# A change to a kernel

A Trainium2 kernel in Tile for eight cores. Each change is traced through the code before it is run; then its result is given, and at the end why.

## The inputs

From the reference program:

~~~python
D_MODEL = 1024
BATCH = 1
SEQ = 4096
DEPTH = 1
D_MIX = D_MODEL
D_ATTN = D_MIX // 2
D_POOL = D_MIX - D_ATTN
HEAD_DIM = 64
N_Q_HEADS = D_ATTN // HEAD_DIM
N_KV_HEADS = 2
Q_PER_KV = N_Q_HEADS // N_KV_HEADS
D_KV = N_KV_HEADS * HEAD_DIM
WINDOW = 128
BLOCK = 128
N_BUCKETS = 32
MAX_DISTANCE = 128
POOL_WINDOWS = (2, 4, 8, 16)
N_POOL_GROUPS = len(POOL_WINDOWS)
POOL_GROUP = D_POOL // N_POOL_GROUPS
D_IN = 2 * D_ATTN + 2 * D_KV + 2 * D_POOL
EPS = 1e-6
NEG = -1e30
kernel_name = "hymba_bidir_swa_pool_hybrid"
_drawn_inputs = setup_float32
def setup_float32(seed: int = 0) -> dict:
    key = jax.random.key(0)
    ks = jax.random.split(key, 10)
    f32 = jnp.float32
    x = jax.random.normal(ks[0], (BATCH, SEQ, D_MODEL), f32)
    pre_norm_g = 1.0 + 0.05 * jax.random.normal(ks[1], (DEPTH, D_MODEL), f32)
    w_in = jax.random.normal(ks[2], (DEPTH, D_MODEL, D_IN), f32) * D_MODEL ** -0.5
    rel_bias = 0.5 * jax.random.normal(ks[3], (N_BUCKETS, N_Q_HEADS), f32)
    attn_sink = 0.5 * jax.random.normal(ks[4], (DEPTH, N_Q_HEADS), f32)
    pool_w = jax.random.normal(ks[5], (DEPTH, N_POOL_GROUPS, POOL_GROUP, POOL_GROUP), f32) * POOL_GROUP ** -0.5
    pool_scale = 1.0 + 0.1 * jax.random.normal(ks[6], (DEPTH, D_POOL), f32)
    w_out = jax.random.normal(ks[7], (DEPTH, D_MIX, D_MODEL), f32) * D_MIX ** -0.5
    post_norm_g = 1.0 + 0.05 * jax.random.normal(ks[8], (DEPTH, D_MODEL), f32)
    return {"x": x, "pre_norm_g": pre_norm_g, "w_in": w_in, "rel_bias": rel_bias,
            "attn_sink": attn_sink, "pool_w": pool_w, "pool_scale": pool_scale,
            "w_out": w_out, "post_norm_g": post_norm_g}
def setup_float32(seed=0):
    import zlib
    import numpy as np
    out = dict(_drawn_inputs(seed))
    spreads = {}
    factors = {'attn_sink': 8.0}
    for name, (base, spread) in spreads.items():
        noise = np.random.default_rng([zlib.crc32(name.encode()), seed]).standard_normal(out[name].shape)
        drawn = base * np.exp(spread * noise) if base else spread * noise
        out[name] = __import__('jax').numpy.asarray(drawn.astype(out[name].dtype))
    for name, factor in factors.items():
        out[name] = (out[name] * factor).astype(out[name].dtype)
    return out
def setup_inputs():
    return {k: jnp.asarray(v).astype(jnp.bfloat16) for k, v in setup_float32(0).items()}
~~~

## The kernel

This version passes the check below.

~~~python
import numpy as np
import ml_dtypes
from concourse import mybir, bass
from concourse.libnrt import logical_to_physical_core_id, PhysicalAddress, get_dma_mask_from_physical
BF = mybir.dt.bfloat16
F32 = mybir.dt.float32
AF = mybir.ActivationFunctionType
OP = mybir.AluOpType
NB = 4
NEG = -1e30
SEQ = 4096
EPS = 1e-6
def input_shard_spec():
    return {"x": (None, ("core_a", "core_b", "hbm"), None)}
def core_of(arm, r):
    phys = logical_to_physical_core_id(arm.logical - arm.logical % 8 + r, arm.node_id_4)
    return PhysicalAddress.from_phys(phys, node_id=arm.node_id_4)
def bucket(rel):
    n = abs(rel)
    r = 16 if rel > 0 else 0
    if n < 8:
        return r + n
    k = 0
    while n * n >= 64 * 2 ** (k + 1):
        k += 1
    return r + min(8 + k, 15)
def bucket_table():
    t = np.zeros((33, 512), np.float32)
    for i in range(512):
        rel = i - 255
        if abs(rel) <= 128:
            t[bucket(rel), i] = 1.0
        else:
            t[32, i] = NEG
    return t.astype(ml_dtypes.bfloat16)
def pool_coef(t, s, w):
    left = w // 2
    right = w - 1 - left
    lo, hi = max(t - left, 0), min(t + right + 1, SEQ)
    c = 1.0 / (hi - lo) if lo <= s < hi else 0.0
    return 0.5 * (c - (1.0 if s == t else 0.0))
def pool_tables():
    ws = (2, 4, 8, 16)
    W = 4 * 16
    mid = np.zeros((128, 4, 144), np.float32)
    for g, w in enumerate(ws):
        base = 1024
        for s in range(128):
            for t in range(128):
                mid[s, g, t] = pool_coef(base + t, base + s, w)
            for t in range(8):
                mid[s, g, 128 + t] = pool_coef(base + t, base - 128 + s, w)
                mid[s, g, 136 + t] = pool_coef(base + 120 + t, base + 128 + s, w)
    per = np.zeros((8, 128, 4, 272), np.float32)
    for c in range(8):
        per[c, :, :, 0:128] = mid[:, :, 0:128]
        per[c, :, :, 128:256] = mid[:, :, 0:128]
        b0, b3 = c * 512, c * 512 + 384
        for g, w in enumerate(ws):
            for s in range(16):
                for t in range(16):
                    if b0 == 0:
                        per[c, s, g, t] = pool_coef(b0 + t, b0 + s, w)
                    if b3 + 128 == SEQ:
                        per[c, 112 + s, g, 128 + 112 + t] = pool_coef(b3 + 112 + t, b3 + 112 + s, w)
            for s in range(64):
                for t in range(8):
                    if b0 > 0:
                        per[c, s, g, 256 + t] = pool_coef(b0 + t, b0 - 64 + s, w)
                    if b3 + 128 < SEQ:
                        per[c, 64 + s, g, 264 + t] = pool_coef(b3 + 120 + t, b3 + 128 + s, w)
    bf = ml_dtypes.bfloat16
    return mid.reshape(128, -1).astype(bf), per.reshape(1024, -1).astype(bf)
def kernel(tc, ins, outs):
    nc = tc.nc
    PE, POOL = mybir.EngineType.PE, mybir.EngineType.Pool
    out = outs[0]
    xv = ins["x"][:].flatten_outer_dims()
    w_in = ins["w_in"][:].flatten_outer_dims().rearrange("(k p) e -> p k e", p=128)
    w_out = ins["w_out"][:].flatten_outer_dims().rearrange("(k p) e -> p k e", p=128)
    cst_np = np.zeros((128, 640), ml_dtypes.bfloat16)
    cst_np[:, 0:128] = np.eye(128)
    cst_np[0:33, 128:640] = bucket_table()
    cst_d = nc.inline_tensor(cst_np, name="cst")
    mid_np, per_np = pool_tables()
    mid_d = nc.inline_tensor(mid_np, name="poolmid")
    per_d = nc.inline_tensor(per_np, name="poolper")
    msk = np.zeros((1024, 2), np.float32)
    msk[0:128, 0] = NEG
    msk[896:1024, 1] = NEG
    msk_d = nc.inline_tensor(msk, name="edgemask")
    fdram = nc.dram_tensor("fbias", (8, 512), BF)
    with tc.tile_pool(name="base", bufs=1) as base, \
            tc.tile_pool(name="psum", bufs=1, space=bass.MemoryType.PSUM) as ps:
        def proj(shape=(128, 512), dt=F32):
            return ps.tile(list(shape), dt, tag="proj", bufs=8, name="proj")
        xo = [base.tile([128, 1024], BF, name=f"x{b}") for b in range(NB)]
        cst = base.tile([128, 640], BF, name="cst")
        gp12 = base.tile([12, 128], BF, name="gp12")
        snk = base.tile([128, 8], BF, name="snk")
        em = base.tile([128, 2], F32, name="em")
        rb = base.tile([33, 8], BF, name="rb")
        mhalf = base.tile([128, 1], F32, name="mhalf")
        nc.gpsimd.memset(mhalf[:], -0.5)
        warm = base.tile([128, 2], F32, name="warm")
        nc.scalar.activation(warm[:, 0:1], mhalf[:], AF.Exp)
        nc.gpsimd.tensor_tensor(warm[:, 1:2], warm[:, 0:1], mhalf[:], OP.pow)
        def loadx(b):
            nc.sync.dma_start(out=xo[b][:], in_=xv[b * 128:(b + 1) * 128, :])
        loadx(0)
        nc.sync.dma_start(out=rb[0:32, :], in_=ins["rel_bias"][:])
        loadx(1)
        nc.sync.dma_start(out=cst[:], in_=cst_d[:])
        nc.sync.dma_start(out=gp12[0:8, :], in_=ins["pre_norm_g"][:].flatten().rearrange("(k p) -> k p", p=128))
        nc.sync.dma_start(out=gp12[8:12, :], in_=ins["pool_scale"][:].flatten().rearrange("(k p) -> k p", p=128))
        nc.sync.dma_start(out=snk[:], in_=ins["attn_sink"][:].flatten_outer_dims().broadcast_to([128, 8]))
        loadx(2)
        loadx(3)
        idn, bt = cst[:, 0:128], cst[0:33, 128:640]
        nc.gpsimd.memset(rb[32:33, :], 1.0)
        KV = base.tile([128, 6, 640], BF, name="KV")
        QT = base.tile([128, 4, NB, 128], BF, name="QT")
        U = [base.tile([128, 512], BF, name=f"U{j}") for j in range(5)]
        sga = base.tile([128, 4, 512], BF, name="sga")
        sgp = base.tile([128, 4, 512], BF, name="sgp")
        aT = base.tile([128, 4, 512], BF, name="aT")
        pT = base.tile([128, 4, 512], BF, name="pT")
        wo = base.tile([128, 8, 1024], BF, name="wo")
        gpo = base.tile([128, 1024], BF, name="gpo")
        bias = [base.tile([128, 8, 384], BF, name=f"bias{i}") for i in range(3)]
        pmid = base.tile([128, 4, 144], BF, name="pmid")
        pper = base.tile([128, 4, 272], BF, name="pper")
        pw = base.tile([128, 4, 128], BF, name="pw")
        gT = base.tile([128, 12], F32, name="gT")
        snkn = base.tile([128, 8], F32, name="snkn")
        ys = [base.tile([128, 1024], BF, name=f"y{b}") for b in range(NB)]
        sbh = [base.tile([128, 388], F32, name=f"sb{h}") for h in range(8)]
        zz = base.tile([128, 512], BF, name="zz")
        syn = base.tile([128, 8, 8], BF, name="syn")
        nc.vector.memset(zz[:], 0.0)
        nc.vector.memset(KV[:].rearrange("p j c -> p (j c)"), 0.0)
        nc.vector.memset(U[4][:], 0.0)
        with tc.tile_pool(name="win", bufs=1) as wp:
            W = wp.tile([128, 8, 2304], BF, name="W")
            xT = wp.tile([128, 8, 512], BF, name="xT")
            def loadw(lo, hi):
                nc.sync.dma_start(out=W[:, :, lo:hi], in_=w_in[:, :, lo:hi])
            loadw(512, 768)
            def inproj(dst, lo):
                for k in range(8):
                    nc.tensor.matmul(dst[:], lhsT=W[:, k, lo:lo + 128], rhs=xT[:, k, :], start=k == 0, stop=k == 7)
            def rows(dst, b, lo, n):
                for k in range(8):
                    nc.tensor.matmul(dst, lhsT=xT[:, k, b * 128:(b + 1) * 128], rhs=W[:, k, lo:lo + n], start=k == 0, stop=k == 7)
            def silu(dst, p):
                th = base.tile([128, 512], F32, tag="th", bufs=2, name="th")
                nc.scalar.activation(th[:], p[:], AF.Tanh, scale=0.5)
                nc.vector.scalar_tensor_tensor(dst, th[:], 1.0, p[:], OP.add, OP.mult)
            with tc.manual_schedule(engines={PE, POOL, mybir.EngineType.DVE, mybir.EngineType.Activation, mybir.EngineType.SP}):
                wps = ps.tile([128, 512], F32, tag="proj", bufs=8, name="wps")
                for i in range(8):
                    nc.tensor.matmul(wps[:], lhsT=zz[:, 0:128], rhs=zz[:], start=True, stop=True)
                tp0 = proj((128, 12), BF)
                nc.tensor.transpose(tp0[:], gp12[:], cst[0:12, 0:12])
                nc.vector.tensor_copy(gT[:], tp0[:])
                fps = proj()
                nc.tensor.matmul(fps[0:8, :], lhsT=rb[:], rhs=bt, start=True, stop=True)
                def spin(n):
                    for i in range(n):
                        nc.tensor.matmul(wps[:], lhsT=zz[:, 0:128], rhs=zz[:], start=True, stop=True)
                def stats(b):
                    ms = base.tile([128, 2], F32, tag="ms", bufs=4, name="ms")
                    sq = wp.tile([128, 1024], BF, tag="sqa", bufs=1, name="sqa")
                    nc.scalar.activation(sq[:], xo[b][:], AF.Square, scale=1.0 / 32, accum_out=ms[:, 0:1])
                    nc.gpsimd.tensor_scalar(ms[:, 1:2], ms[:, 0:1], EPS, 1.0, OP.add, OP.mult)
                    nc.gpsimd.tensor_tensor(ms[:, 1:2], ms[:, 1:2], mhalf[:], OP.pow)
                    return ms
                xss = {}
                def scale(b):
                    xss[b] = wp.tile([128, 1024], BF, tag="xs", bufs=3, name="xs")
                    nc.vector.tensor_scalar(xss[b][:], xo[b][:], ms[b][:, 1:2], None, OP.mult)
                def xpose(b):
                    if b % 2 == 0:
                        tps[b // 2] = [ps.tile([128, 4, 256], BF, tag="proj", bufs=8, name="xtp") for _ in range(2)]
                    tp = tps[b // 2]
                    for k in range(8):
                        nc.tensor.transpose(tp[k // 4][:, k % 4, (b % 2) * 128:(b % 2) * 128 + 128], xss[b][:, k * 128:(k + 1) * 128], idn)
                def evac(pr, ks, eng):
                    for k in ks:
                        dst, src_ = xT[:, k, pr * 256:(pr + 1) * 256], tps[pr][k // 4][:, k % 4, :]
                        if eng == "a":
                            nc.scalar.activation(dst, src_, AF.Copy, scale=gT[:, k:k + 1])
                        else:
                            nc.vector.tensor_scalar(dst, src_, gT[:, k:k + 1], None, OP.mult)
                def vproj(b, p):
                    rows(p[:, (b % 2) * 128:(b % 2) * 128 + 128], b, 640, 128)
                    if b % 2:
                        nc.vector.tensor_copy(KV[:, b:b + 2, 512:640], p[:, 0:256].rearrange("p (b c) -> p b c", b=2))
                def kproj(pr):
                    p = proj((128, 256))
                    for k in range(8):
                        nc.tensor.matmul(p[:], lhsT=W[:, k, 512:640], rhs=xT[:, k, pr * 256:(pr + 1) * 256], start=k == 0, stop=k == 7)
                    for kv in range(2):
                        for r in range(2):
                            c = (kv * 2 + r) * 128
                            dst = KV[64 * r:64 * r + 64, 1 + 2 * pr:3 + 2 * pr, c:c + 128]
                            srcp = p[64 * kv:64 * kv + 64, :].rearrange("p (b c) -> p b c", b=2)
                            if kv == r:
                                nc.vector.tensor_copy(dst, srcp)
                            else:
                                nc.scalar.activation(dst, srcp, AF.Copy)
                tps = {}
                ms = [stats(b) for b in range(NB)]
                scale(0)
                spin(2)
                xpose(0)
                spin(2)
                fsb = base.tile([8, 512], BF, name="fsb")
                nc.vector.tensor_copy(fsb[:], fps[0:8, :])
                fw = nc.sync.dma_start(out=fdram[:], in_=fsb[:])
                loadw(0, 512)
                src = bass.AP(fdram, 0, [[1, 128], [512, 8], [1, 384]])
                fr = nc.sync.dma_start(out=bias[1][:], in_=src)
                tc.add_manual_dep(fr.ins, fw.ins.name, mybir.DependencyInfo(mybir.DependencyClass.Sync, mybir.DependencyReason.DATA), reason="bias table")
                scale(1)
                xpose(1)
                spin(4)
                evac(0, (0, 1), "d")
                evac(0, (5, 6, 7), "a")
                scale(2)
                evac(0, (2, 3, 4), "d")
                scale(3)
                xpose(2)
                pv0 = proj((128, 256))
                vproj(0, pv0)
                vproj(1, pv0)
                xpose(3)
                nc.vector.tensor_scalar(snkn[:], snk[:], -1.0, None, OP.mult)
                evac(1, (0, 1, 2, 3), "d")
                evac(1, (4, 5, 6, 7), "a")
                kproj(0)
                pv1 = proj((128, 256))
                vproj(2, pv1)
                vproj(3, pv1)
                kproj(1)
                for h in range(8):
                    nc.vector.tensor_copy(sbh[h][:, 384:385], snkn[:, h:h + 1])
                pid = nc.sync.partition_id()
                loadw(768, 1280)
                loadw(1280, 1792)
                nc.sync.dma_start(out=em[:], in_=msk_d[:][bass.ds(pid * 128, 128), :])
                loadw(1792, 2304)
                nc.sync.dma_start(out=pmid[:], in_=mid_d[:].rearrange("p (g c) -> p g c", g=4))
                nc.sync.dma_start(out=pper[:], in_=per_d[:][bass.ds(pid * 128, 128), :].rearrange("p (g c) -> p g c", g=4))
                nc.sync.dma_start(out=pw[:], in_=ins["pool_w"][:].flatten_outer_dims().rearrange("(g c) d -> c g d", g=4))
                for i in range(2):
                    nc.sync.dma_start(out=wo[:, i * 4:(i + 1) * 4, :], in_=w_out[:, i * 4:(i + 1) * 4, :])
                nc.sync.dma_start(out=gpo[:], in_=ins["post_norm_g"][:].flatten_outer_dims().broadcast_to([128, 1024]))
            halo = [KV[:, 0, :], KV[:, 5, :]]
            def exchange(cc, sem, pairs, acq):
                for arm in tc.SwitchCoreId([POOL], n=128):
                    rank = arm.logical % 8
                    tot = 0
                    for (dr, dst, src_) in pairs:
                        if 0 <= rank + dr < 8:
                            to = core_of(arm, rank + dr)
                            cc.remote_dma(dst, src_, remote_sem=sem, pid=to.pnc, routing_id=to.rid,
                                          dma_engine_mask=get_dma_mask_from_physical(arm.pa.phys, to.phys))
                        if 0 <= rank - dr < 8:
                            fr_ = core_of(arm, rank - dr)
                            tot += get_dma_mask_from_physical(fr_.phys, arm.pa.phys).bit_count()
                    cc.wait_entry_barrier(synchronizes=acq)
                    cc.wait_inc(sem, tot, acquire=acq)
            with tc.collective(replica_groups=[list(range(8))], shared_outs=halo + [U[4][:], syn[:]], sems=3) as cc:
                exchange(cc, cc.sems[0], [(1, KV[:, 0, :], KV[:, 4, :]), (-1, KV[:, 5, :], KV[:, 1, :])], halo)
                with tc.manual_schedule(engines={PE}):
                    def qproj(j):
                        p = proj()
                        inproj(p, j * 128)
                        nc.scalar.activation(QT[:, j, :, ::-1], p[:].rearrange("p (b q) -> p b q", b=4), AF.Copy, scale=0.125)
                    qproj(0)
                    for i, lo in ((0, 0), (2, 256)):
                        nc.gpsimd.tensor_copy(bias[i][:, :, 128 - lo // 2:384 - lo // 2], bias[1][:, :, 128 - lo // 2:384 - lo // 2])
                        nc.gpsimd.tensor_scalar(bias[i][:, :, lo:lo + 128], bias[1][:, :, lo:lo + 128], em[:, i // 2:i // 2 + 1], 0.0, OP.add, OP.add)
                    def ga(j):
                        p = proj()
                        inproj(p, 768 + j * 128)
                        silu(sga[:, j, :], p)
                    def gp(j):
                        p = proj()
                        inproj(p, 1792 + j * 128)
                        silu(sgp[:, j, :], p)
                    def uproj(b):
                        p = proj()
                        rows(p[:], b, 1280, 512)
                        nc.scalar.activation(U[b][:], p[:], AF.Copy)
                    order = (1, 2, 0, 3)
                    PTs, Ps, dgs = {}, {}, {}
                    def scores(D):
                        b = order[D // 2]
                        btile = bias[0 if b == 0 else (2 if b == 3 else 1)]
                        ss = []
                        for j in (2 * (D % 2), 2 * (D % 2) + 1):
                            for r in range(2):
                                c = (j // 2 * 2 + r) * 128
                                s_ = ps.tile([128, 3, 128], F32, tag="proj", bufs=8, name="S")
                                nc.tensor.matmul(s_[:], lhsT=QT[64 * r:64 * r + 64, j, b, :], rhs=KV[64 * r:64 * r + 64, b:b + 3, c:c + 128],
                                                 start=True, stop=True)
                                ss.append((j, r, s_))
                        for p2 in range(2):
                            nm = base.tile([128, 6], F32, tag="nm", bufs=5, name="nm")
                            for j, r, s_ in ss[2 * p2:2 * p2 + 2]:
                                h = 2 * j + r
                                sb = sbh[h]
                                nc.vector.tensor_tensor_reduce(sb[:, 0:384], s_[:].rearrange("p a b -> p (a b)"), btile[:, h, :], -1.0, snkn[:, h:h + 1],
                                                               OP.add, OP.min, nm[:, r:r + 1])
                                P = base.tile([128, 388], BF, tag="P", bufs=8, name="P")
                                nc.scalar.activation(P[:, 0:385], sb[:, 0:385], AF.Exp, bias=nm[:, r:r + 1], scale=-1.0, accum_out=nm[:, 2 + r:3 + r])
                                Ps.setdefault(2 * D + j % 2, []).append(P)
                            nc.vector.reciprocal(nm[:, 4:6], nm[:, 2:4])
                            dg = base.tile([128, 2, 128], BF, tag="dg", bufs=4, name="dg")
                            for r in range(2):
                                nc.vector.tensor_scalar(dg[:, r, :], idn, nm[:, 4 + r:5 + r], 0.5, OP.mult, OP.mult)
                            dgs[2 * D + p2] = dg
                    def transposes(s):
                        b, j = order[s // 4], s % 4
                        if j == 0:
                            PTs[b] = base.tile([128, 3, 8, 128], BF, tag="PT", bufs=2, name="PT")
                        for r in range(2):
                            tps = ps.tile([128, 3, 128], F32, tag="proj", bufs=8, name="tps")
                            for kb in range(3):
                                nc.tensor.matmul(tps[:, kb, :], lhsT=Ps[s][r][:, kb * 128:(kb + 1) * 128], rhs=dgs[s][:, r, :], start=True, stop=True)
                            nc.scalar.activation(PTs[b][:, :, 2 * j + r, :], tps[:], AF.Copy)
                    def pv(b, kvs=(0, 1)):
                        o = proj((128, 4, 128))
                        for kv in kvs:
                            for kb in range(3):
                                for r in range(2):
                                    nc.tensor.matmul(o[64 * r:64 * r + 64, kv * 2:kv * 2 + 2, :],
                                                     lhsT=KV[:, b + kb, 512 + kv * 64:576 + kv * 64],
                                                     rhs=PTs[b][:, kb, kv * 4 + r:kv * 4 + 4:2, :], start=kb == 0, stop=kb == 2)
                        lo, hi = 2 * kvs[0], 2 * kvs[-1] + 2
                        nc.vector.tensor_tensor(aT[:, lo:hi, b * 128:(b + 1) * 128], o[:, lo:hi, ::-1], sga[:, lo:hi, b * 128:(b + 1) * 128], OP.mult)
                    T = transposes
                    qproj(1), qproj(2)
                    scores(0)
                    qproj(3), ga(0)
                    scores(1)
                    ga(1), T(0), ga(2), T(1)
                    scores(2)
                    ga(3), T(2), uproj(3), T(3), uproj(0)
                exchange(cc, cc.sems[1], [(1, U[4][0:64, :], U[3][64:128, :]), (-1, U[4][64:128, :], U[0][0:64, :])], [U[4][:]])
                cc.remote_dma_broadcast_einops(syn[:], zz[:, 0:8], remote_sem=cc.sems[2], repeat="R p f -> S p R f")
                cc.wait_inc(cc.sems[2], 16, acquire=[syn[:]])
            with tc.manual_schedule(engines={PE}):
                yTs = {}
                def poolA(g):
                    p = proj()
                    gs = slice(g * 128, (g + 1) * 128)
                    for b in range(NB):
                        m = pper[:, g, 0:128] if b == 0 else (pper[:, g, 128:256] if b == 3 else pmid[:, g, 0:128])
                        nc.tensor.matmul(p[:, b * 128:(b + 1) * 128], lhsT=U[b][:, gs], rhs=m, start=b == 0, stop=False)
                    for b in range(NB):
                        if b < 3:
                            nc.tensor.matmul(p[:, (b + 1) * 128:(b + 1) * 128 + 8], lhsT=U[b][:, gs], rhs=pmid[:, g, 128:136], start=False, stop=False)
                        if b > 0:
                            nc.tensor.matmul(p[:, b * 128 - 8:b * 128], lhsT=U[b][:, gs], rhs=pmid[:, g, 136:144], start=False, stop=False)
                    nc.tensor.matmul(p[:, 0:8], lhsT=U[4][:, gs], rhs=pper[:, g, 256:264], start=False, stop=False)
                    nc.tensor.matmul(p[:, 504:512], lhsT=U[4][:, gs], rhs=pper[:, g, 264:272], start=False, stop=True)
                    yT = base.tile([128, 512], BF, tag="yT", bufs=2, name="yT")
                    nc.scalar.activation(yT[:], p[:], AF.Copy)
                    yTs[g] = yT
                def poolB(g):
                    yT = yTs[g]
                    p2 = proj()
                    nc.tensor.matmul(p2[:], lhsT=pw[:, g, :], rhs=yT[:], start=True, stop=True)
                    nc.vector.scalar_tensor_tensor(pT[:, g, :], p2[:], gT[:, 8 + g:9 + g], sgp[:, g, :], OP.mult, OP.mult)
                scores(3)
                uproj(1), T(4), pv(1), uproj(2), T(5), gp(0)
                scores(4)
                gp(1), T(6), poolA(0), gp(2), T(7), poolA(1), poolB(0)
                scores(5)
                pv(2), gp(3), T(8), poolA(2), poolB(1), poolA(3), poolB(2), T(9)
                mxs, sts = {}, {}
                def outmm(b, i, es):
                    if b not in sts:
                        sts[b] = base.tile([128, 4], F32, tag="st", bufs=2, name="st")
                        mxs[b] = [None, None]
                    if mxs[b][i] is None:
                        mxs[b][i] = proj()
                    for e in es:
                        src_ = aT if e < 4 else pT
                        nc.tensor.matmul(mxs[b][i][:], lhsT=src_[:, e % 4, b * 128:(b + 1) * 128],
                                         rhs=wo[:, e, i * 512:(i + 1) * 512], start=e == 4, stop=e == 3)
                def outhalf(b, i, es=(4, 5, 6, 0, 1, 2, 7, 3)):
                    outmm(b, i, es)
                    mx, st = mxs[b][i], sts[b]
                    sq2 = base.tile([128, 512], BF, tag="sq2", bufs=1, name="sq2")
                    nc.scalar.activation(sq2[:], mx[:], AF.Square, scale=1.0 / 32, accum_out=st[:, i:i + 1])
                    if i == 0:
                        return
                    nc.gpsimd.tensor_scalar(st[:, 2:3], st[:, 0:1], EPS, st[:, 1:2], OP.add, OP.add)
                    nc.gpsimd.tensor_tensor(st[:, 3:4], st[:, 2:3], mhalf[:], OP.pow)
                    t = [base.tile([128, 512], BF, tag="t", bufs=4, name="t") for _ in range(2)]
                    nc.vector.scalar_tensor_tensor(t[0][:], mxs[b][0][:], st[:, 3:4], gpo[:, 0:512], OP.mult, OP.mult)
                    nc.scalar.activation(t[1][:], mxs[b][1][:], AF.Copy, scale=st[:, 3:4])
                    eng = nc.vector
                    eng.tensor_tensor(ys[b][:, 0:512], t[0][:], xo[b][:, 0:512], OP.add)
                    nc.vector.tensor_tensor(t[1][:], t[1][:], gpo[:, 512:1024], OP.mult)
                    eng.tensor_tensor(ys[b][:, 512:1024], t[1][:], xo[b][:, 512:1024], OP.add)
                outmm(1, 0, (4, 5, 6, 0)), poolB(3), outhalf(1, 0, (1, 2, 7, 3))
                scores(6)
                outhalf(1, 1), T(10), outhalf(2, 0), T(11)
                scores(7)
                pv(0), outhalf(2, 1), T(12), outhalf(0, 0), T(13), outhalf(0, 1)
                T(14), T(15)
                outmm(3, 0, (4, 5, 6, 7)), pv(3, (0,)), outmm(3, 1, (4, 5, 6, 7)), pv(3, (1,))
                outmm(3, 0, (0, 1)), outmm(3, 1, (0, 1)), outhalf(3, 0, (2, 3)), outhalf(3, 1, (2, 3))
        with tc.tile_pool(name="late", bufs=1) as lp:
            stage = lp.tile([128, 8, NB, 1024], BF, name="stage")
            ov = out[:].flatten_outer_dims().rearrange("(r b p) d -> p r b d", r=8, p=128)
            with tc.collective(replica_groups=[list(range(8))], shared_outs=[stage[:]], sems=NB) as cc:
                for b in (1, 2, 0, 3):
                    for arm in tc.SwitchCoreId([POOL], n=128):
                        rank = arm.logical % 8
                        pa0 = core_of(arm, 0)
                        if rank:
                            mask = get_dma_mask_from_physical(arm.pa.phys, pa0.phys)
                            cc.remote_dma(stage[:, rank, b, :], ys[b][:], remote_sem=cc.sems[b],
                                          pid=pa0.pnc, routing_id=pa0.rid, dma_engine_mask=mask)
                        else:
                            cc.wait_entry_barrier(synchronizes=[stage[:, 1:8, b, :]])
                            tot = sum(get_dma_mask_from_physical(core_of(arm, r).phys, pa0.phys).bit_count() for r in range(1, 8))
                            cc.wait_inc(cc.sems[b], tot, acquire=[stage[:, 1:8, b, :]])
            is0 = pid == 0
            for b in (1, 2, 0, 3):
                nc.sync.dma_start(out=ov[:, 0, b, :], in_=ys[b][:], cond=is0)
                nc.sync.dma_start(out=ov[:, 1:8, b, :], in_=stage[:, 1:8, b, :], cond=is0)
~~~

## The check

Each version is built for the chip and then run in the instruction-level simulator with its race detector on. The run must end, and the outputs must be finite and agree with the reference within bounds. A version can fail by a data race, a semaphore race, a deadlock, NaN or inf, wrong values, a read of memory that it has not written, or a refusal by the build. The simulator fills memory that was never written with NaN and refuses most reads of bytes that still belong to an earlier tile. Tile gives a tile its slot at its first write; tiles of one tag take their slots in the order in which the code first writes them, while other ready work may be reordered; a deadlock over slots is found when the kernel is built.

## Change 1, to the kernel above

~~~diff
--- before.py
+++ after.py
@@ -348,7 +348,9 @@
                     scores(1)
                     ga(1), T(0), ga(2), T(1)
                     scores(2)
-                    ga(3), T(2), uproj(3), T(3), uproj(0)
+                    ga(3), T(2), uproj(3), T(3)
+                    scores(3)
+                    uproj(0), T(4)
                 exchange(cc, cc.sems[1], [(1, U[4][0:64, :], U[3][64:128, :]), (-1, U[4][64:128, :], U[0][0:64, :])], [U[4][:]])
                 cc.remote_dma_broadcast_einops(syn[:], zz[:, 0:8], remote_sem=cc.sems[2], repeat="R p f -> S p R f")
                 cc.wait_inc(cc.sems[2], 16, acquire=[syn[:]])
@@ -375,13 +377,11 @@
                     p2 = proj()
                     nc.tensor.matmul(p2[:], lhsT=pw[:, g, :], rhs=yT[:], start=True, stop=True)
                     nc.vector.scalar_tensor_tensor(pT[:, g, :], p2[:], gT[:, 8 + g:9 + g], sgp[:, g, :], OP.mult, OP.mult)
-                scores(3)
-                uproj(1), T(4), pv(1), uproj(2), T(5), gp(0)
+                uproj(1), pv(1), uproj(2), T(5)
                 scores(4)
-                gp(1), T(6), poolA(0), gp(2), T(7), poolA(1), poolB(0)
-                scores(5)
-                pv(2), gp(3), T(8), poolA(2), poolB(1), poolA(3), poolB(2), T(9)
-                mxs, sts = {}, {}
+                gp(0), T(6), gp(1), T(7), poolA(0), gp(2), poolA(1), pv(2), poolB(0), gp(3)
+                T(8), poolA(2), poolB(1), T(9), poolA(3)
+                mxs, sts, ws = {}, {}, []
                 def outmm(b, i, es):
                     if b not in sts:
                         sts[b] = base.tile([128, 4], F32, tag="st", bufs=2, name="st")
@@ -397,10 +397,21 @@
                     mx, st = mxs[b][i], sts[b]
                     sq2 = base.tile([128, 512], BF, tag="sq2", bufs=1, name="sq2")
                     nc.scalar.activation(sq2[:], mx[:], AF.Square, scale=1.0 / 32, accum_out=st[:, i:i + 1])
+                    last = b == 3
+                    if last:
+                        if i == 0:
+                            ws[:] = [base.tile([128, 512], F32, tag="th", bufs=2, name="w") for _ in range(2)]
+                        nc.vector.tensor_tensor(ws[i][:], mx[:], gpo[:, i * 512:(i + 1) * 512], OP.mult)
                     if i == 0:
+                        nc.gpsimd.tensor_scalar(st[:, 2:3], st[:, 0:1], EPS, 0.0, OP.add, OP.add)
                         return
-                    nc.gpsimd.tensor_scalar(st[:, 2:3], st[:, 0:1], EPS, st[:, 1:2], OP.add, OP.add)
-                    nc.gpsimd.tensor_tensor(st[:, 3:4], st[:, 2:3], mhalf[:], OP.pow)
+                    nc.gpsimd.tensor_scalar(st[:, 3:4], st[:, 1:2], st[:, 2:3], -0.5, OP.add, OP.pow)
+                    if last:
+                        t = base.tile([128, 512], BF, tag="t", bufs=4, name="t")
+                        nc.scalar.activation(t[:], ws[1][:], AF.Copy, scale=st[:, 3:4])
+                        nc.vector.scalar_tensor_tensor(ys[b][:, 0:512], ws[0][:], st[:, 3:4], xo[b][:, 0:512], OP.mult, OP.add)
+                        nc.vector.tensor_tensor(ys[b][:, 512:1024], t[:], xo[b][:, 512:1024], OP.add)
+                        return
                     t = [base.tile([128, 512], BF, tag="t", bufs=4, name="t") for _ in range(2)]
                     nc.vector.scalar_tensor_tensor(t[0][:], mxs[b][0][:], st[:, 3:4], gpo[:, 0:512], OP.mult, OP.mult)
                     nc.scalar.activation(t[1][:], mxs[b][1][:], AF.Copy, scale=st[:, 3:4])
@@ -408,31 +419,34 @@
                     eng.tensor_tensor(ys[b][:, 0:512], t[0][:], xo[b][:, 0:512], OP.add)
                     nc.vector.tensor_tensor(t[1][:], t[1][:], gpo[:, 512:1024], OP.mult)
                     eng.tensor_tensor(ys[b][:, 512:1024], t[1][:], xo[b][:, 512:1024], OP.add)
-                outmm(1, 0, (4, 5, 6, 0)), poolB(3), outhalf(1, 0, (1, 2, 7, 3))
+                outmm(1, 0, (4, 0)), poolB(2), outmm(1, 0, (1, 5)), poolB(3), outhalf(1, 0, (2, 6, 7, 3))
+                scores(5)
+                outhalf(1, 1), T(10)
                 scores(6)
-                outhalf(1, 1), T(10), outhalf(2, 0), T(11)
+                outhalf(2, 0), T(11), outhalf(2, 1)
                 scores(7)
-                pv(0), outhalf(2, 1), T(12), outhalf(0, 0), T(13), outhalf(0, 1)
-                T(14), T(15)
-                outmm(3, 0, (4, 5, 6, 7)), pv(3, (0,)), outmm(3, 1, (4, 5, 6, 7)), pv(3, (1,))
+                pv(0), T(12), outhalf(0, 0), T(13), outhalf(0, 1), T(14)
+                outmm(3, 0, (4, 5, 6, 7)), T(15), pv(3, (0,)), outmm(3, 1, (4, 5, 6, 7)), pv(3, (1,))
                 outmm(3, 0, (0, 1)), outmm(3, 1, (0, 1)), outhalf(3, 0, (2, 3)), outhalf(3, 1, (2, 3))
         with tc.tile_pool(name="late", bufs=1) as lp:
             stage = lp.tile([128, 8, NB, 1024], BF, name="stage")
             ov = out[:].flatten_outer_dims().rearrange("(r b p) d -> p r b d", r=8, p=128)
-            with tc.collective(replica_groups=[list(range(8))], shared_outs=[stage[:]], sems=NB) as cc:
-                for b in (1, 2, 0, 3):
+            full = slice(0, 1024)
+            pieces = [(1, full), (2, full), (0, full), (3, slice(0, 512)), (3, slice(512, 1024))]
+            with tc.collective(replica_groups=[list(range(8))], shared_outs=[stage[:]], sems=len(pieces)) as cc:
+                for i, (b, c) in enumerate(pieces):
                     for arm in tc.SwitchCoreId([POOL], n=128):
                         rank = arm.logical % 8
                         pa0 = core_of(arm, 0)
                         if rank:
                             mask = get_dma_mask_from_physical(arm.pa.phys, pa0.phys)
-                            cc.remote_dma(stage[:, rank, b, :], ys[b][:], remote_sem=cc.sems[b],
+                            cc.remote_dma(stage[:, rank, b, c], ys[b][:, c], remote_sem=cc.sems[i],
                                           pid=pa0.pnc, routing_id=pa0.rid, dma_engine_mask=mask)
                         else:
-                            cc.wait_entry_barrier(synchronizes=[stage[:, 1:8, b, :]])
+                            cc.wait_entry_barrier(synchronizes=[stage[:, 1:8, b, c]])
                             tot = sum(get_dma_mask_from_physical(core_of(arm, r).phys, pa0.phys).bit_count() for r in range(1, 8))
-                            cc.wait_inc(cc.sems[b], tot, acquire=[stage[:, 1:8, b, :]])
+                            cc.wait_inc(cc.sems[i], tot, acquire=[stage[:, 1:8, b, c]])
             is0 = pid == 0
-            for b in (1, 2, 0, 3):
-                nc.sync.dma_start(out=ov[:, 0, b, :], in_=ys[b][:], cond=is0)
-                nc.sync.dma_start(out=ov[:, 1:8, b, :], in_=stage[:, 1:8, b, :], cond=is0)
+            for b, c in pieces:
+                nc.sync.dma_start(out=ov[:, 0, b, c], in_=ys[b][:, c], cond=is0)
+                nc.sync.dma_start(out=ov[:, 1:8, b, c], in_=stage[:, 1:8, b, c], cond=is0)
~~~

### Trace

1. The diff, hunk by hunk.
 - Hunk 1: `scores(3)` and `T(4)` move inside the first collective, before the second `exchange`; `uproj(0)` follows `scores(3)`. Tags `proj`, `P`, `dg`, `nm`, `PT`.
 - Hunk 2: PE order of `uproj`, `pv`, `T`, `gp`, `poolA`, `poolB` changes; `scores(5)` moves later; a list `ws` appears. Tags `proj`, `yT`, `PT`, `P`.
 - Hunk 3: `outhalf` computes `st[:, 2:3]` at `i == 0`, folds add and pow into one Pool `tensor_scalar`, and gives block 3 its own tail with two F32 tiles of tag `th`.
 - Hunk 4: output-phase PE order; `outmm(1, 0)` split in three; `T(15)` after the first `outmm(3, 0)`.
 - Hunk 5: the gather uses five pieces and five semaphores; block 3 goes in halves of 512 columns.

2. Hunk 1, data. `scores(3)` has `order[1]` = 2 and j = 2, 3. It reads `QT[..., 2, :]`, `KV[..., 2:5, ...]` and `bias[1]`. Block 2 touches KV indices 2, 3, 4, none of them a halo (0 or 5). `qproj(2)` and `qproj(3)` precede it. Does the second exchange still have its sources? It sends `U[3][64:128]` and `U[0][0:64]`; `uproj(3)` and `uproj(0)` both come before it in the code. That closes the data question.

3. Hunk 1, Pool order. Can the Pool wait for `cc.sems[1]` block the moved work? `scores` and `transposes` issue on PE, DVE and ACT only. The Pool arms depend on U[0] and U[3], whose producers are `uproj` matmuls and ACT copies that need no Pool result from the second exchange. No cycle between cores arises, as every core sends before it waits.

4. Tag `P`, 8 slots, four tiles per `scores`, two freed per `T`.
 - `scores(2)` reuses those of `scores(0)`: T(0), T(1) done.
 - `scores(3)` reuses those of `scores(1)`, s = 2, 3: T(2), T(3) done just before.
 - `scores(4)` reuses s = 4, 5: T(4) in hunk 1 and T(5) in hunk 2 precede it.
 - `scores(5)` reuses s = 6, 7: done.
 - `scores(6)` reuses s = 8, 9: T(8), T(9) done.
 - `scores(7)` reuses s = 10, 11: T(10) before `scores(6)`, T(11) between `outhalf(2, 0)` and `outhalf(2, 1)`.
 Tag `dg`, 4 slots with two per `scores`, has the same period of two `scores` and closes on the same lines.
 `nm` and `sbh` are released by ACT and DVE work. The longest chain passes through a `P` or `dg` slot, already covered.

5. Tag `PT`, 2 slots, first written at T(0), T(4), T(8), T(12) for blocks 1, 2, 0, 3. T(8) needs the slot read by `pv(1)`, which sits between `uproj(1)` and `uproj(2)`. T(12) needs the slot read by `pv(2)`, placed before `poolB(0)`. Both readers come earlier on PE. Are the readers themselves fed? `pv(1)` needs T(0) to T(3); `pv(2)` needs T(4) to T(7), and T(7) stands before `poolA(0)`. `pv(0)` needs T(8) to T(11); T(11) precedes `scores(7)`. `pv(3)` follows T(15). All closed.

6. Pooling order. `poolA(0)` reads U[0..3] and U[4]; `uproj(1)` and `uproj(2)` come before `scores(4)`, and U[4] is acquired by the exchange. Tag `yT`, 2 slots: `poolA(2)` takes the slot of `yTs[0]`, read by `poolB(0)`; `poolA(3)` takes that of `yTs[1]`, read by `poolB(1)`. PE order is poolA(0), poolA(1), poolB(0), poolA(2), poolB(1), poolA(3), poolB(2), poolB(3). Each reader precedes the reuse. `sgp` for g = 0..3 is produced by `gp(0)` to `gp(3)`, the last before T(8), so every `poolB(g)` finds its gate.

7. Split of `outmm(1, 0)`: (4, 0), then (1, 5), then (2, 6, 7, 3). All eight e occur once; e = 4 carries `start`, e = 3 carries `stop` and is last. pT 0 comes from `poolB(0)`, pT 1 from `poolB(1)`, pT 2 from `poolB(2)` between the first two pieces, pT 3 from `poolB(3)` before the last. Does `poolB(2)`'s `start=True` destroy the open sum? The Trainium skill (PSUM page) limits what a first matmul clears to one 2 KiB bank and its quadrants, and `p2` is another live tile. Each [128, 512] F32 tile fills exactly one bank, so the groups do not share one.

8. Tag `proj`, 8 slots, from `outmm(1, 0)` numbered 0: mx10 = 0, poolB 1 and 2, S of `scores(5)` 3–6, mx11 7, T(10) 8–9. Under strict rotation tile 8 needs mx10 released. Its last reader needs `st[:, 3:4]`, hence mx11, whose matmuls precede T(10) on PE. Next S 10–13, mx20 14, T(11) 15–16, mx21 17, S 18–21, `pv(0)` 22. Tile 22 needs mx20 freed, and mx21 precedes it. T(12) 23–24, mx00 25, T(13) 26–27, mx01 28, T(14) 29–30, mx30 31, T(15) 32–33. Tile 33 needs mx00 freed after mx01, already issued. `pv` 34, mx31 35, `pv` 36 need mx01 at most. No cycle.

9. Block 3 accumulation. mx30 gets 4, 5, 6, 7, then 0, 1, then 2, 3; mx31 likewise. aT 0, 1 come from `pv(3, (0,))` and aT 2, 3 from `pv(3, (1,))`, both before their readers. Start and stop fall on the first and last matmul.

10. Statistics. At `i == 0`: `st[:, 2:3]` = st0 + EPS + 0. At `i == 1`: (st1 + st2) ** -0.5, the old value. The operands are F32 SBUF, so the ban on Pool in PSUM is respected. Is a `[P, 1]` scalar beside an immediate accepted on Pool? The bias edge uses `em[:, ...], 0.0` in that form. Is pow as the second op of a Pool `tensor_scalar` accepted? The kernel had pow on Pool only in `tensor_tensor`; the Trainium skill does not say. This stays a residual risk of refusal. Tag `st`, 2 slots: block 0 follows block 1's completed tail, block 3 follows block 2's.

11. Block 3 tail. `ws[0]` and `ws[1]` are F32 [128, 512], the `th` shape and dtype, so no space grows. The last `silu` users are gp(2) and gp(3), whose DVE readers wait for nothing later. `ws[0]` is written at `i == 0` and `ws[1]` at `i == 1`, before the ACT Copy reads `ws[1]`. DVE and ACT both read `mx`: the PSUM page makes simultaneous same-bank access an error, and Tile serializes such pairs within a tensor. The result is mx·g·rstd + x in both halves, with one PSUM input in the multiply and none in the rest. Values agree apart from rounding.

12. The gather. `pieces` has five entries with sems 0..4 each used once, so the two halves of block 3 cannot meet one another's wait. Rank r sends `ys[3][:, 0:512]` to `stage[:, r, 3, 0:512]`, then 512:1024; rank 0 waits on the bit counts of seven masks. Does the count depend on transfer width? The halo exchanges use the same bit count with 640 and 512 columns, while the old gather used 1024, so the width does not enter it. Rank 0's acquire covers exactly the slice read by the matching output DMA, and its own row comes from `ys[b][:, c]`. The five pieces cover all four blocks. How the builder implements the fifth entry barrier is not printed, but each is issued per piece in the same order on every core.

13. Forecast. No slot cycle, missing writer or shared semaphore was found. The riskiest new access is the early half of block 3, closed by `remote_sem=cc.sems[i]` with `cc.wait_inc(cc.sems[i], tot, acquire=[stage[:, 1:8, b, c]])`. The only open point is acceptance of pow in the Pool `tensor_scalar`, which nothing printed forbids. A pass is expected.

Verdict before the run: it passes the check (chance of passing: 82 in 100).

### Result

The version was refused by the build.

~~~text
AssertionError: tensor_scalar on nc.gpsimd: op0=add and op1=pow must each be one of bypass, add, subtract, mult, max, min, is_equal, is_gt, is_ge, is_le, is_lt, the Pool engine's TENSOR_SCALAR op set (neuron-cc: NCC_IXCG966 "Instruction engine check failed (Pool)"; a bit-vector op pair is a Vector-engine-only form there, NCC_IBIR766). not_equal and the bit-vector ops run on nc.vector.tensor_scalar; divide, pow, mod and abs_max on neither engine's tensor_scalar
~~~

## Trying a fix

Step 10 left this open: `op0=add and op1=pow` in the message is the `i == 1` line `nc.gpsimd.tensor_scalar(st[:, 3:4], st[:, 1:2], st[:, 2:3], -0.5, OP.add, OP.pow)`. The repair keeps the early EPS sum and takes pow through Pool `tensor_tensor` with `mhalf`, as `stats` does.

~~~diff
--- before.py
+++ after.py
@@ -406,5 +406,6 @@
                         nc.gpsimd.tensor_scalar(st[:, 2:3], st[:, 0:1], EPS, 0.0, OP.add, OP.add)
                         return
-                    nc.gpsimd.tensor_scalar(st[:, 3:4], st[:, 1:2], st[:, 2:3], -0.5, OP.add, OP.pow)
+                    nc.gpsimd.tensor_scalar(st[:, 3:4], st[:, 1:2], st[:, 2:3], 0.0, OP.add, OP.add)
+                    nc.gpsimd.tensor_tensor(st[:, 3:4], st[:, 3:4], mhalf[:], OP.pow)
                     if last:
                         t = base.tile([128, 512], BF, tag="t", bufs=4, name="t")
~~~

The first line now uses only add, with a tile scalar and an immediate as in the edge bias, and the second repeats the in-place pow of `stats`. No tile or slot is added, and the exponent stays -0.5. The refusal stopped the build early, so a fault in the new slot order, the `th` tiles or the five gather semaphores could still be hidden. The recount of slots and counts in steps 4 to 12 holds, so a pass is likely. Chance of passing: 86 in 100.

The patched version passed the check.

The pass confirms that pow was the refused op and that the early `EPS` line with `OP.add, OP.add` is accepted; the other hunks passed together, so none is proven alone, and the patched version was not run on a chip. The patch cures the fault. It gives up the folding of add and pow into one instruction, so Pool issues two at `i == 1`. No other `OP.pow` stands in a `tensor_scalar`.

## Why change 1 failed

The rule that decides the case comes from the build's message: both ops of a `tensor_scalar` on `nc.gpsimd` must belong to the Pool engine's op set, and pow runs on neither engine's `tensor_scalar`. Before change 1, a Pool `tensor_scalar` with two adds formed the sum, and a separate `nc.gpsimd.tensor_tensor` with `mhalf` took the power, so no op lay outside the set.

On a chip. The build refuses this version, so no program exists and nothing reaches a chip.

The trace in hindsight. Step 10 reached the exact line and asked the right question, "Is pow as the second op of a Pool `tensor_scalar` accepted?", then left it as "a residual risk of refusal". Step 13 wrote that "nothing printed forbids" it and forecast a pass. The absence of a rule was counted as permission.

The printed code gave a warning. Every `OP.pow` in the kernel that passed is a `tensor_tensor` against `mhalf`. `stats` even spends a separate instruction: a `tensor_scalar` with `EPS, 1.0, OP.add, OP.mult`, whose multiplication by 1.0 does nothing, followed by the pow. A memset tile of -0.5 and an idle second op are odd unless the fused form is refused. That points to the rule without stating it.

Step 10's other test, on `em[:, ...], 0.0`, settled only the mix of a pointer scalar and an immediate, with `OP.add, OP.add`. The order and slot findings of steps 4 to 9 agree with the pass of the patched version, which leaves those lines alone.

One side remark in the trace is loose, though it does not bear on the refusal. Step 3 speaks of a Pool wait for `cc.sems[1]`, but `cc.wait_inc` itself, as called here, executes nothing and holds no engine; this core's later accesses to the buffers in `acquire=` wait for the count.

To carry over. When a change fuses two instructions into one `tensor_scalar`, check each op against the set the message prints for that engine; `pow` passing in a Pool `tensor_tensor` does not show that it is allowed in `tensor_scalar`.
